# A change to a kernel

A Trainium2 kernel in Tile. Each change is traced through the code before it is run; then its result is given, and at the end why.

## The inputs

From the reference program:

~~~python
D_MODEL = 2048
BATCH = 1
SEQ = 256
DEPTH = 1
N_MEM = 256
EPS = 1e-5
D_MIX = D_MODEL
D_A = D_MIX // 2
D_B = D_MIX - D_A
CHUNK = 128
A_GROUPS = 8
A_GROUP_DIM = D_A // A_GROUPS
HEAD_DIM = 64
B_Q_HEADS = D_B // HEAD_DIM
B_KV_HEADS = 2
B_GROUP = B_Q_HEADS // B_KV_HEADS
WINDOW = 128
BLOCK = 128
X_HEADS = 4
X_HEAD_DIM = D_MODEL // X_HEADS
D_FF = 5632
IN_COLS = 2 * D_A + D_B + 2 * B_KV_HEADS * HEAD_DIM
NEG = -1e30
kernel_name = "hybrid_sgu_swa_sink_macaron_layer"
_drawn_inputs = setup_inputs
def setup_inputs(seed: int = 0) -> dict:
    key = jax.random.key(seed)
    ks = jax.random.split(key, 32)
    L, D, F = DEPTH, D_MODEL, D_FF
    def nrm(k, shape, scale):
        return jax.random.normal(k, shape, dtype=jnp.float32) * scale
    def gain(k, shape):
        return 1.0 + 0.05 * jax.random.normal(k, shape, dtype=jnp.float32)
    return {
        "x": nrm(ks[0], (BATCH, SEQ, D), 1.0),
        "mem": nrm(ks[1], (BATCH, N_MEM, D), 1.0),
        "g_ffn1": gain(ks[2], (L, D)),
        "w1_gate": nrm(ks[3], (L, D, F), D ** -0.5),
        "w1_up": nrm(ks[4], (L, D, F), D ** -0.5),
        "w1_down": nrm(ks[5], (L, F, D), F ** -0.5),
        "g_mix": gain(ks[6], (L, D)),
        "w_in": nrm(ks[7], (L, D, IN_COLS), D ** -0.5),
        "g_v": gain(ks[8], (L, D_A)),
        "w_s": nrm(ks[9], (L, A_GROUPS, CHUNK, CHUNK), 0.5 * CHUNK ** -0.5),
        "b_s": 1.0 + 0.1 * jax.random.normal(ks[10], (L, A_GROUPS, CHUNK), dtype=jnp.float32),
        "sinks": nrm(ks[11], (L, B_Q_HEADS), 0.5),
        "g_a_out": gain(ks[12], (L, D_A)),
        "g_b_out": gain(ks[13], (L, D_B)),
        "w_out": nrm(ks[14], (L, D_MIX, D), D_MIX ** -0.5),
        "g_x": gain(ks[15], (L, D)),
        "g_mem": gain(ks[16], (L, D)),
        "w_xq": nrm(ks[17], (L, D, D), D ** -0.5),
        "w_xkv": nrm(ks[18], (L, D, 2 * D), D ** -0.5),
        "w_xo": nrm(ks[19], (L, D, D), D ** -0.5),
        "g_ffn2": gain(ks[20], (L, D)),
        "w2_gate": nrm(ks[21], (L, D, F), D ** -0.5),
        "w2_up": nrm(ks[22], (L, D, F), D ** -0.5),
        "w2_down": nrm(ks[23], (L, F, D), F ** -0.5),
        "g_final": gain(ks[24], (D,)),
    }
def setup_inputs(seed=0):
    import zlib
    import numpy as np
    out = dict(_drawn_inputs(seed))
    spreads = {}
    factors = {'g_v': 7.448, 'sinks': 4.316, 'g_x': 8.0, 'g_mem': 8.0, 'g_ffn2': 3.952}
    for name, (base, spread) in spreads.items():
        noise = np.random.default_rng([zlib.crc32(name.encode()), seed]).standard_normal(out[name].shape)
        drawn = base * np.exp(spread * noise) if base else spread * noise
        out[name] = __import__('jax').numpy.asarray(drawn.astype(out[name].dtype))
    for name, factor in factors.items():
        out[name] = (out[name] * factor).astype(out[name].dtype)
    return out
~~~

## The kernel

This version passes the check below. Parts that the changes do not touch are left out, as marked.

~~~python
from contextlib import ExitStack
import concourse.bass as bass
import concourse.tile as tile
from concourse import mybir
from concourse.masks import make_identity
from concourse._compat import with_exitstack
F32 = mybir.dt.float32
F32R = mybir.dt.float32r
AF = mybir.ActivationFunctionType
ALU = mybir.AluOpType
AX = mybir.AxisListType
P = 128
T = 256
TB = 2
D = 2048
DA = 1024
EPS = 1e-5
WARM = 9
NEG = -1e30
NG = D // 512
G_FFN1, G_MIX, G_X, G_MEM, G_FFN2, G_Y, B_S = 0, 16, 32, 48, 64, 80, 96
N_SMALL = 104
@with_exitstack
def layer_kernel(
# ... lines 25 to 39 stand in the diff
    w_out: bass.AP,
# ... lines 41 to 55 stand in the diff
    acc = ctx.enter_context(tc.tile_pool(name="acc", bufs=4, space=bass.MemoryType.PSUM))
    trp = ctx.enter_context(tc.tile_pool(name="trp", bufs=4, space=bass.MemoryType.PSUM))
    uid = [0]
    def nm(s):
        uid[0] += 1
        return f"{s}_{uid[0]}"
    def m4(s):
        return mid.tile([P, 1024], F32, tag="m4", name=nm(s))
    def s2(s):
        return tmp.tile([P, 512], F32, tag="s2", name=nm(s))
    def bank(s):
        return trp.tile([P, 512], F32, tag="tr", name=nm(s))
    warm = const.tile([P, P], F32, name="warm")
    nc.vector.memset(warm, 0.0)
    nc.scalar.copy(tiny.tile([P, 1], F32, tag="warmed", name="warmed"), warm[:, :1])
    wps = bank("warm")
    for i in range(WARM):
        nc.tensor.matmul(wps[:, :P], warm, warm, start=True, stop=True)
    ident = const.tile([P, P], F32, name="ident")
    make_identity(nc, ident)
    sm = const.tile([P, N_SMALL], F32, name="sm")
# ... lines 77 to 79 left out
    mhalf = const.tile([P, 2], F32, name="mhalf")
# ... lines 81 to 83 left out
    nc.gpsimd.affine_select(
        out=band[:, :P], in_=band[:, :P], compare_op=ALU.is_gt, fill=NEG,
        base=0, pattern=[[1, P]], channel_multiplier=-1,
    )
    nc.gpsimd.affine_select(
        out=band[:, P:], in_=band[:, P:], compare_op=ALU.is_ge, fill=NEG,
        base=0, pattern=[[-1, P]], channel_multiplier=1,
    )
    h = const.tile([P, TB, D], F32, name="h")
    def rstd_of(parts, n, width, nt=TB):
        ss = tiny.tile([P, nt], F32, tag="ss", name=nm("ss"))
        if n > 1:
            nc.vector.tensor_reduce(out=ss, in_=parts, axis=AX.X, op=ALU.add)
        else:
            ss = parts.rearrange("p t n -> p (t n)")
        ms = tiny.tile([P, nt], F32, tag="ms", name=nm("ms"))
        nc.vector.tensor_scalar(ms, ss, 1.0 / width, EPS, op0=ALU.mult, op1=ALU.add)
        rs = tiny.tile([P, nt], F32, tag="rs", name=nm("rs"), bufs=8)
        nc.gpsimd.tensor_tensor(rs, ms, mhalf[:, :nt], ALU.pow)
        return rs
# ... lines 104 to 113 stand in the diff
            out=lo, in0=src, scalar=g, in1=hi.bitcast(F32), op0=ALU.mult, op1=ALU.subtract
        )
    def split(hi, lo, src):
        nc.scalar.copy(hi, src)
        nc.vector.tensor_tensor(lo, src, hi.bitcast(F32), ALU.subtract)
# ... lines 119 to 253 stand in the diff
        src = pkv[tb][:, :P].rearrange("p (g d) -> p g d", g=2)
        for dup in range(2):
            nc.vector.tensor_scalar_mul(k2[:, :, dup, :], src, rs2[:, tb:tb + 1])
        v2 = const.tile([P, P], F32, name=f"vv{tb}")
        nc.vector.tensor_scalar_mul(v2, pkv[tb][:, P:256], rs2[:, tb:tb + 1])
        kd.append(k2)
        vv.append(v2)
    kT = s2("kT").rearrange("p (g t) -> p g t", g=2)
    pk = bank("kTp")
    for g in range(2):
        for tb in range(TB):
            nc.tensor.transpose(
                pk[:, (g * TB + tb) * P:(g * TB + tb + 1) * P],
                kd[tb][:, g, :, :].rearrange("p a d -> p (a d)"), ident,
            )
# ... lines 269 to 280 stand in the diff
            for i in range(2):
                for tb in range(TB):
                    col = (j * 4 + c + i) * P
                    nc.tensor.transpose(
                        pt[:, (i * TB + tb) * P:(i * TB + tb + 1) * P],
                        qs[tb][:, col:col + P], ident,
# ... lines 287 to 293 stand in the diff
    nc.gpsimd.affine_select(
        out=wsv, in_=wsv, compare_op=ALU.is_ge, fill=0.0,
        base=0, pattern=[[0, 8], [1, P]], channel_multiplier=-1,
    )
    gv = m4("gv")
# ... lines 299 to 311 stand in the diff
            out=v[tb], in0=v[tb], scalar=rsv[:, tb:tb + 1], in1=gv, op0=ALU.mult, op1=ALU.mult
# ... lines 313 to 338 stand in the diff
        ns = n + 1
        per = 4 // ns
        span = P * ns
        for half in range(2):
            po = bank("wop")
            den = tiny.tile([P, 8], F32, tag="den", name=nm("den"))
            esk = tiny.tile([P, 8], F32, tag="esk", name=nm("esk"))
            for q0 in [b + par for par in range(2) for b in range(0, 8, 2 * per)]:
                hs = slice(q0, q0 + 2 * per - 1, 2)
                ps = bank("sc")
                pv = ps.rearrange("p (a s) -> p a s", a=per)
                for a in range(per):
                    hd = half * 8 + q0 + 2 * a
                    r = (hd % 2) * 64
                    nc.tensor.matmul(
                        pv[:, a, :],
                        qT[hd // 8][r:r + 64, (hd // 2) % 4, n * P:(n + 1) * P],
                        kT[r:r + 64, hd // 8, T - span if n else 0:T if n else P],
                        start=True, stop=True,
                    )
                sc = s2("scs")
                sv = sc.rearrange("p (a s) -> p a s", a=per)
# ... lines 361 to 377 left out
                for a in range(per):
                    for b in range(ns):
                        at = (a * ns + b) * P
                        nc.tensor.transpose(
                            pt[:, at:at + P], sv[:, a, b * P:(b + 1) * P], ident
                        )
                pts = s2("pTs")
                nc.vector.tensor_copy(pts, pt)
                for a in range(per):
                    for b in range(ns):
                        at = (a * ns + b) * P
                        nc.tensor.matmul(
                            po[:, (q0 + 2 * a) * 64:(q0 + 2 * a + 1) * 64],
                            pts[:, at:at + P],
                            vv[b][:, half * 64:(half + 1) * 64],
                            start=b == 0, stop=b == ns - 1,
                        )
            nc.scalar.activation(esk, esk, AF.Exp)
            nc.vector.tensor_tensor(den, den, esk, ALU.add)
            nc.vector.reciprocal(den, den)
            nc.vector.tensor_tensor(
                yb[n][:, half * 512:(half + 1) * 512].rearrange("p (a d) -> p a d", a=8),
                po.rearrange("p (a d) -> p a d", a=8),
# ... lines 401 to 437 stand in the diff
            ps = bank(s)
# ... lines 439 to 471 stand in the diff
        for tb in range(TB):
            passes = [(q[:, k, tb * P:(tb + 1) * P], m[:, k, :])
                      for k in range(4) for q, m in ((qh, kh), (qh, kl), (ql, kh))]
            products(pv[:, tb, :], passes)
        mx = tiny.tile([P, TB], F32, tag="xmx", name=nm("xmx"))
        nc.vector.tensor_reduce(out=mx, in_=pv, axis=AX.X, op=ALU.max)
        nc.vector.tensor_scalar_mul(mx, mx, -XS)
        pr = s2("pr").rearrange("p (b m) -> p b m", b=2)
        den = tiny.tile([P, TB], F32, tag="xden", name=nm("xden"))
        for tb in range(TB):
            nc.scalar.activation(
                pr[:, tb, :], pv[:, tb, :], AF.Exp, bias=mx[:, tb:tb + 1], scale=XS,
# ... lines 484 to 486 left out
        for tb in range(TB):
            nc.vector.tensor_scalar_mul(pr[:, tb, :], pr[:, tb, :], den[:, tb:tb + 1])
        pt = bank("xpT")
        ptv = pt.rearrange("p (b t) -> p b t", b=2)
        for b in range(2):
            for tb in range(TB):
                nc.tensor.transpose(
                    ptv[:, b, tb * P:(tb + 1) * P], pr[:, tb, b * P:(b + 1) * P], ident
                )
        ph, pl = [
            tmp.tile([P, 512], F32R, tag="s2", name=nm("xpTs")).rearrange("p (b t) -> p b t", b=2)
            for _ in range(2)
# ... lines 499 to 523 stand in the diff
        nc.gpsimd.dma_start(g, rows[1:2, j * 1024:(j + 1) * 1024].to_broadcast([P, 1024]))
        gf.append(g)
    partsf = [tiny.tile([P, NG], F32, tag="partsf", name=nm("partsf")) for _ in range(TB)]
    hg = [[None] * NG for _ in range(TB)]
    def on_final(j, tb):
        hb = h[:, tb, j * 512:(j + 1) * 512]
        square_into(partsf[tb][:, j:j + 1], hb, 512)
        hg[tb][j] = s2("hg")
# ... lines 532 to 538 stand in the diff
            o = hg[tb][i]
            if i == 1 or i > tb + 2:
                nc.scalar.activation(o, o, AF.Copy, scale=rsf)
            else:
                nc.vector.tensor_scalar_mul(o, o, rsf)
            nc.sync.dma_start(out[tb * P:(tb + 1) * P, i * 512:(i + 1) * 512], o)
def kernel(**inputs):
    import numpy as np
    import concourse.bacc as bacc
    from concourse.bass_utils import run_bass_kernel_spmd
    a = {k: np.asarray(v) for k, v in inputs.items()}
    def cols(g):
        return g.reshape(-1, P).T
    x = a["x"].reshape(T, D)
    mem = a["mem"].reshape(T, D)
    g_y = np.concatenate([a["g_a_out"][0], a["g_b_out"][0]])
    small = np.concatenate(
        [cols(a["g_ffn1"][0]), cols(a["g_mix"][0]), cols(a["g_x"][0]), cols(a["g_mem"][0]),
         cols(a["g_ffn2"][0]), cols(g_y), a["b_s"][0].T], axis=1,
    )
    rows = np.zeros((2, D), a["g_final"].dtype)
    rows[0, :DA] = a["g_v"][0]
# ... lines 561 to 567 stand in the diff
        "rows": rows,
# ... lines 569 to 587 stand in the diff
    ]
    args.append(nc.dram_tensor("out", (T, D), F32, kind="ExternalOutput").ap())
    with tile.TileContext(nc) as tc:
        layer_kernel(tc, *args)
    r = run_bass_kernel_spmd(nc, [arrays], core_ids=[0])
    return r.results[0]["out"].reshape(1, T, D)
~~~

## The check

Each version is built for the chip and then run in the instruction-level simulator with its race detector on. The run must end, and the outputs must be finite and agree with the reference within bounds. A version can fail by a data race, a semaphore race, a deadlock, NaN or inf, wrong values, a read of memory that it has not written, or a refusal by the build. The simulator fills memory that was never written with NaN and refuses most reads of bytes that still belong to an earlier tile. Tile gives a tile its slot at its first write; tiles of one tag take their slots in the order in which the code first writes them, while other ready work may be reordered; a deadlock over slots is found when the kernel is built.

## Change 1, to the kernel above

~~~diff
--- before.py
+++ after.py
@@ -25,15 +25,13 @@
     ctx: ExitStack,
     tc: tile.TileContext,
     x: bass.AP,
-    xT: bass.AP,
     mem: bass.AP,
     memT: bass.AP,
     small: bass.AP,
     rows: bass.AP,
     sinks: bass.AP,
     wsT: bass.AP,
-    w1_gate: bass.AP,
-    w1_up: bass.AP,
+    w1_gu: bass.AP,
     w1_down: bass.AP,
     w_in: bass.AP,
     w_in_kv: bass.AP,
@@ -41,15 +39,14 @@
     w_xq: bass.AP,
     w_xkv: bass.AP,
     w_xo: bass.AP,
-    w2_gate: bass.AP,
-    w2_up: bass.AP,
+    w2_gu: bass.AP,
     w2_down: bass.AP,
     out: bass.AP,
 ):
     nc = tc.nc
     const = ctx.enter_context(tc.tile_pool(name="const", bufs=1))
     stream = ctx.enter_context(tc.tile_pool(name="stream", bufs=2))
-    tp = ctx.enter_context(tc.tile_pool(name="tp", bufs=8))
+    fp = ctx.enter_context(tc.tile_pool(name="fp", bufs=5))
     mid = ctx.enter_context(tc.tile_pool(name="mid", bufs=12))
     tmp = ctx.enter_context(tc.tile_pool(name="tmp", bufs=8))
     tiny = ctx.enter_context(tc.tile_pool(name="tiny", bufs=4))
@@ -104,10 +101,6 @@
     def square_into(parts_ap, src, width):
         junk = s2("junk")
         nc.scalar.activation(junk[:, :width], src, AF.Square, accum_out=parts_ap)
-    def pair(s):
-        hi = tp.tile([P, 4, T], F32R, tag="hi", name=nm(s + "h"))
-        lo = tp.tile([P, 4, T], F32R, tag="lo", name=nm(s + "l"))
-        return hi, lo
     def split_scaled(hi, lo, src, g):
         nc.scalar.activation(hi, src, AF.Copy, scale=g)
         nc.vector.scalar_tensor_tensor(
@@ -119,135 +112,348 @@
     def products(o, passes):
         for i, (a, b) in enumerate(passes):
             nc.tensor.matmul(o, a, b, start=i == 0, stop=i == len(passes) - 1)
-    def group_from_rows(s, src, gcol=None, into=None):
-        if into is None:
-            hi, lo = pair(s)
+    NAMES = {
+        "N": ("A11", "A21", "A12", "A22"),
+        "C": ("A11", "A12", "A21", "A22", "S3", "S5"),
+        "S": ("A11", "A22", "A12", "S3", "S1", "S2", "S4"),
+    }
+    LAID = {
+        "N": ((0, 0), (0, 1), (1, 0), (1, 1)),
+        "C": ((0, 0), (1, 0), (0, 1), (1, 1)),
+        "S": ((0, 1), (0, 0), (1, 1), (1, 0)),
+    }
+    class Pair:
+        def __init__(self, s, kind, slot=None):
+            self.kind = kind
+            slot = slot or ("S" if kind == "S" else "C")
+            n, bufs = (7, 3) if slot == "S" else (6, 5)
+            hi = fp.tile([P, n, P], F32R, tag="h" + slot, name=nm(s + "h"), bufs=bufs)
+            lo = fp.tile([P, n, P], F32R, tag="l" + slot, name=nm(s + "l"), bufs=bufs)
+            k = len(NAMES[kind])
+            self.hi, self.lo = hi[:, :k, :], lo[:, :k, :]
+        def __getitem__(self, name):
+            i = NAMES[self.kind].index(name)
+            return self.hi[:, i, :], self.lo[:, i, :]
+    def fill_sums(s, p, raw):
+        f = s2(s + "f").rearrange("p (k t) -> p k t", k=4)
+        if p.kind == "C":
+            f = f[:, :2, :]
+            nc.vector.tensor_tensor(f, raw[:, 0:2, :], raw[:, 2:4, :], ALU.subtract)
+            split(p.hi[:, :4, :], p.lo[:, :4, :], raw)
+            split(p.hi[:, 4:, :], p.lo[:, 4:, :], f)
         else:
-            hi, lo = [into(s).rearrange("p (k t) -> p k t", k=4) for _ in range(2)]
-        for half in range(2):
-            ps = bank(s)
-            pv = ps.rearrange("p (k t) -> p k t", k=2)
-            for i in range(2):
+            nc.vector.tensor_tensor(
+                f[:, 0:2, :], raw[:, 0:1, :].to_broadcast([P, 2, P]), raw[:, 1:3, :], ALU.subtract
+            )
+            split(p.hi[:, :3, :], p.lo[:, :3, :], raw[:, 1:, :])
+            nc.vector.tensor_tensor(f[:, 2, :], raw[:, 1, :], f[:, 1, :], ALU.subtract)
+            nc.vector.tensor_tensor(f[:, 3, :], raw[:, 3, :], f[:, 2, :], ALU.subtract)
+            split(p.hi[:, 3:, :], p.lo[:, 3:, :], f)
+    def transposed(s, kind, src):
+        ps = bank(s).rearrange("p (k t) -> p k t", k=4)
+        for i, (k, tb) in enumerate(LAID[kind]):
+            nc.tensor.transpose(ps[:, i, :], src(tb, k), ident)
+        return ps
+    def row_tile(kind, v, k):
+        return v[:, k::2, :] if kind == "C" else v[:, 2 * k:2 * k + 2, :]
+    def pair_from_rows(s, kind, src, gcol=None):
+        ps = transposed(s, kind, src)
+        p = Pair(s, kind)
+        if kind == "N":
+            for k in range(2):
+                g = sm[:, gcol + k:gcol + k + 1]
+                split_scaled(row_tile("N", p.hi, k), row_tile("N", p.lo, k), row_tile("N", ps, k), g)
+            return p
+        raw = s2(s + "r").rearrange("p (k t) -> p k t", k=4)
+        for k in range(2):
+            g = sm[:, gcol + k:gcol + k + 1]
+            nc.scalar.activation(row_tile(kind, raw, k), row_tile(kind, ps, k), AF.Copy, scale=g)
+        fill_sums(s, p, raw)
+        return p
+    def pair_from_dram(s, srcT, i, gcol):
+        raw = s2(s + "r").rearrange("p (k t) -> p k t", k=2)
+        nc.sync.dma_start(raw, srcT[i * T:(i + 1) * T, :].rearrange("(k p) t -> p k t", p=P))
+        p = Pair(s, "N")
+        for k in range(2):
+            c = gcol + 2 * i + k
+            v = raw[:, k, :].rearrange("p (b t) -> p b t", b=2)
+            split_scaled(row_tile("N", p.hi, k), row_tile("N", p.lo, k), v, sm[:, c:c + 1])
+        return p
+    SLOT = {"B12": 0, "B11": 1, "B22": 2, "B21": 3}
+    PLAIN = (
+        ("11", ("A11", "B11"), ("A12", "B21")),
+        ("22", ("A21", "B12"), ("A22", "B22")),
+        ("12", ("A11", "B12"), ("A12", "B22")),
+        ("21", ("A21", "B11"), ("A22", "B21")),
+    )
+    MIXED = (
+        ("P2", ("A11", "B11"), ("A12", "B21")),
+        ("Q5", ("A21", "B12"), ("A22", "B22")),
+        ("Q3", ("S3", "B12"), ("S5", "B22")),
+        ("Q4", ("A21", "B11"), ("A22", "B21")),
+    )
+    SEVEN = (
+        ("P1", ("A11", "B11")),
+        ("P2", ("A12", "B21")),
+        ("Q3", ("S4", "B22")),
+        ("Q5", ("S1", "T1")),
+        ("Q7", ("S3", "T3")),
+        ("Q6", ("S2", "T2")),
+        ("Q4", ("A22", "T4")),
+    )
+    PRODUCTS = {"N": PLAIN, "C": MIXED, "S": SEVEN}
+    class Unit:
+        def __init__(self, s, kinds):
+            self.s = s
+            self.kinds = kinds
+            self.left = {}
+            for kind in kinds:
+                for name, *terms in PRODUCTS[kind]:
+                    self.left[name] = self.left.get(name, 0) + 3 * len(terms)
+            self.begun = set()
+            self.banks = {}
+        def __getitem__(self, name):
+            return self.banks[name]
+        def mm(self, name, a, b):
+            if name not in self.banks:
+                pool, tag = (trp, "tr") if name in ("P1", "Q6", "Q7") else (acc, "acc")
+                self.banks[name] = pool.tile([P, 512], F32, tag=tag, name=nm(self.s + name))
+            (ah, al), (bh, bl) = a, b
+            for x, y in ((ah, bh), (al, bh), (ah, bl)):
+                self.left[name] -= 1
+                nc.tensor.matmul(
+                    self.banks[name], x, y, start=name not in self.begun, stop=self.left[name] == 0
+                )
+                self.begun.add(name)
+        def chunk(self, w, p, pieces=False):
+            s = self.s
+            raw = stream.tile([P, 4, 512], F32, tag="raw", name=nm(s + "w"), bufs=3)
+            wh = stream.tile([P, 4, 512], F32R, tag="wh", name=nm(s + "wh"))
+            wl = stream.tile([P, 4, 512], F32R, tag="wl", name=nm(s + "wl"))
+            b = {}
+            if p.kind == "S":
+                nc.sync.dma_start(raw, w)
+                t = stream.tile([P, 4, 512], F32, tag="t", name=nm(s + "t"), bufs=1)
+                th = stream.tile([P, 4, 512], F32R, tag="th", name=nm(s + "th"), bufs=1)
+                tl = stream.tile([P, 4, 512], F32R, tag="tl", name=nm(s + "tl"), bufs=1)
+                split(wh[:, 1:, :], wl[:, 1:, :], raw[:, 1:, :])
+                nc.vector.tensor_tensor(
+                    t[:, 0:2, :], raw[:, 1:3, :], raw[:, 0:1, :].to_broadcast([P, 2, 512]), ALU.add
+                )
+                nc.vector.tensor_tensor(t[:, 2, :], t[:, 0, :], raw[:, 2, :], ALU.add)
+                nc.vector.tensor_tensor(t[:, 3, :], t[:, 2, :], raw[:, 3, :], ALU.add)
+                split(th, tl, t)
+                for i, name in enumerate(("T1", "T3", "T2", "T4")):
+                    b[name] = th[:, i, :], tl[:, i, :]
+            elif pieces:
+                for i in (1, 3, 0, 2):
+                    nc.sync.dma_start(raw[:, i, :], w[:, i, :])
+                    split(wh[:, i, :], wl[:, i, :], raw[:, i, :])
+            else:
+                nc.sync.dma_start(raw, w)
+                split(wh, wl, raw)
+            for name, i in SLOT.items():
+                b[name] = wh[:, i, :], wl[:, i, :]
+            for name, *terms in PRODUCTS[p.kind]:
+                for an, bn in terms:
+                    self.mm(name, p[an], b[bn])
+    BLOCKS = (("11", 0, 0), ("22", 1, 1), ("12", 0, 1), ("21", 1, 0))
+    def unit(s, w, cb, pairs):
+        u = Unit(s, [p.kind for p in pairs])
+        for i, p in enumerate(pairs):
+            u.chunk(w[i, cb], p)
+        return {(tb, j): u[name] for name, tb, j in BLOCKS}
+    def narrow_unit(s, w, pairs):
+        ps = [acc.tile([P, 512], F32, tag="acc", name=nm(s)) for _ in range(TB)]
+        for c in range(2):
+            raw = stream.tile([P, 8, 256], F32, tag="raw", name=nm(s + "w"), bufs=3)
+            wh = stream.tile([P, 8, 256], F32R, tag="wh", name=nm(s + "wh"))
+            wl = stream.tile([P, 8, 256], F32R, tag="wl", name=nm(s + "wl"))
+            nc.sync.dma_start(raw, w[c, 0])
+            split(wh, wl, raw)
+            for k in range(8):
+                p = pairs[(c * 8 + k) // 2]
                 for tb in range(TB):
-                    nc.tensor.transpose(
-                        pv[:, i, tb * P:(tb + 1) * P], src(tb, 2 * half + i), ident
-                    )
-            k0 = 2 * half
-            if gcol is None:
-                split(hi[:, k0:k0 + 2, :], lo[:, k0:k0 + 2, :], pv)
-            else:
-                for i in range(2):
-                    g = sm[:, gcol + k0 + i:gcol + k0 + i + 1]
-                    split_scaled(hi[:, k0 + i, :], lo[:, k0 + i, :], pv[:, i, :], g)
-        return hi, lo
-    def group_from_dram(s, srcT, gi, gcol):
-        raw = m4(s + "r").rearrange("p (k t) -> p k t", k=4)
-        hi, lo = pair(s)
-        def fill(k0, n):
-            r = gi * 512 + k0 * P
-            nc.sync.dma_start(
-                raw[:, k0:k0 + n, :],
-                srcT[r:r + n * P, :].rearrange("(k p) t -> p k t", p=P),
-            )
-            for k in range(k0, k0 + n):
-                c = gcol + gi * 4 + k
-                split_scaled(hi[:, k, :], lo[:, k, :], raw[:, k, :], sm[:, c:c + 1])
-        return (hi, lo), fill
-    def unit(s, w, cb, groups, order=None, r0=0, fills=None, apart=False):
-        kt = w.shape[3]
-        ncol = w.shape[4]
-        n = len(groups) * 4 // kt
-        ps = [acc.tile([P, 512], F32, tag="acc", name=nm(s)) for _ in range(TB)]
-        for at, ci in enumerate(range(n) if order is None else order):
-            raw = stream.tile([P, kt, ncol], F32, tag="raw", name=nm(s + "w"), bufs=3)
-            wh = stream.tile([P, kt, ncol], F32R, tag="wh", name=nm(s + "wh"))
-            wl = stream.tile([P, kt, ncol], F32R, tag="wl", name=nm(s + "wl"))
-            step = kt if fills is None else 1 if at == 0 else 2
-            for k in range(0, kt, step):
-                ks = slice(k, k + step)
-                if fills is not None:
-                    fills[ci](k, step)
-                nc.sync.dma_start(raw[:, ks, :], w[r0 + ci, cb, :, ks, :])
-                split(wh[:, ks, :], wl[:, ks, :], raw[:, ks, :])
-            steps = [(k, tb) for k in range(kt) for tb in range(TB)]
-            if apart and at == n - 1:
-                steps.sort(key=lambda step: step[1])
-            for k, tb in steps:
-                hi, lo = groups[(ci * kt + k) // 4]
-                kg = k % 4
-                sl = slice(tb * P, (tb + 1) * P)
-                o = ps[tb][:, :ncol]
-                first = at == 0 and k == 0
-                last = at == n - 1 and k == kt - 1
-                nc.tensor.matmul(o, hi[:, kg, sl], wh[:, k, :], start=first, stop=False)
-                nc.tensor.matmul(o, hi[:, kg, sl], wl[:, k, :], start=False, stop=False)
-                nc.tensor.matmul(o, lo[:, kg, sl], wh[:, k, :], start=False, stop=last)
+                    hi, lo = p[f"A{tb + 1}{k % 2 + 1}"]
+                    for i, (x, y) in enumerate(((hi, wh), (lo, wh), (hi, wl))):
+                        nc.tensor.matmul(
+                            ps[tb][:, :256], x, y[:, k, :],
+                            start=c + k + i == 0, stop=c == 1 and k == 7 and i == 2,
+                        )
         return ps
-    def ffn(s, groups, rs, wg, wu, wd, on_block, fills=None, apart=False):
-        for p0, p1 in ((0, 4), (4, 8), (8, 11)):
-            acts = []
-            for c in range(p0, p1):
-                pg = unit(s + "g", wg, c, groups, fills=None if c else fills)
-                pu = unit(s + "u", wu, c, groups)
-                if callable(rs):
-                    rs = rs()
-                sg = [s2("sg") for _ in range(TB)]
-                for tb in range(TB):
-                    nc.scalar.activation(sg[tb], pg[tb], AF.Silu, scale=rs[:, tb:tb + 1])
-                for tb in range(TB):
-                    nc.vector.scalar_tensor_tensor(
-                        out=sg[tb], in0=pu[tb], scalar=rs[:, tb:tb + 1], in1=sg[tb],
-                        op0=ALU.mult, op1=ALU.mult,
-                    )
-                acts.append(
-                    group_from_rows(s + "a", lambda tb, i: sg[tb][:, i * P:(i + 1) * P])
+    def mixed_unit(s, w, cb, pairs, early, pre=None, first=False):
+        u = Unit(s, [p.kind for p in pairs] if pre is None else KINDS)
+        last = max(i for i, k in enumerate(u.kinds) if k == "S")
+        for i in range(len(u.kinds)):
+            if pre is not None:
+                pre(i)
+            u.chunk(w[i, cb], pairs[i], pieces=first and i < 2)
+            if i == last:
+                early(u)
+        return u
+    KINDS = "CCSCSCSC"
+    KINDS_D = "CCSCSCSC" + "CCSCCSC" + "CCSCCSC"
+    def early_of(s):
+        got = {}
+        def early(u):
+            p1, v, z = s2(s + "p1"), s2(s + "v"), s2(s + "z")
+            nc.scalar.copy(p1, u["P1"])
+            nc.vector.tensor_tensor(v, u["Q6"], p1, ALU.subtract)
+            nc.vector.tensor_tensor(z, u["Q7"], v, ALU.add)
+            got.update(p1=p1, v=v, z=z)
+        return got, early
+    def add_early(s, c, j0):
+        def early(u):
+            p1, v, z = s2(s + "p1"), s2(s + "v"), s2(s + "z")
+            hb = [[h[:, tb, (j0 + j) * 512:(j0 + j + 1) * 512] for j in range(2)] for tb in range(TB)]
+            nc.scalar.activation(p1, u["P1"], AF.Copy, scale=c)
+            nc.vector.scalar_tensor_tensor(
+                out=v, in0=u["Q6"], scalar=c, in1=p1, op0=ALU.mult, op1=ALU.subtract
+            )
+            nc.vector.scalar_tensor_tensor(
+                out=z, in0=u["Q7"], scalar=c, in1=v, op0=ALU.mult, op1=ALU.add
+            )
+            nc.vector.tensor_tensor(hb[0][0], hb[0][0], p1, ALU.add)
+            nc.vector.tensor_tensor(hb[0][1], hb[0][1], v, ALU.add)
+            nc.vector.tensor_tensor(hb[1][1], hb[1][1], z, ALU.add)
+            nc.vector.tensor_tensor(hb[1][0], hb[1][0], z, ALU.subtract)
+        return early
+    def add_late(u, c, j0, on_block=None):
+        for name, tb, j in (("P2", 0, 0), ("Q5", 1, 1), ("Q5", 0, 1), ("Q3", 0, 1), ("Q4", 1, 0)):
+            hb = h[:, tb, (j0 + j) * 512:(j0 + j + 1) * 512]
+            nc.vector.scalar_tensor_tensor(
+                out=hb, in0=u[name], scalar=c, in1=hb, op0=ALU.mult, op1=ALU.add
+            )
+            if on_block is not None and (name, tb) != ("Q5", 0):
+                on_block(j0 + j, tb)
+    def ffn(s, n1, rs, wgu, wd, on_block, pre=None):
+        acts = []
+        for c in range(11):
+            got, early = early_of(s + "g")
+            u = mixed_unit(s + "g", wgu, c, n1, early, pre=None if c else pre, first=pre is not None and c == 0)
+            if callable(rs):
+                rs = rs()
+            c12, c22 = s2(s + "u"), s2(s + "u")
+            p1, v, z = got["p1"], got["v"], got["z"]
+            nc.vector.tensor_tensor(p1, u["P2"], p1, ALU.add)
+            nc.scalar.activation(p1, p1, AF.Silu, scale=rs[:, 0:1])
+            nc.vector.tensor_tensor(c22, u["Q5"], z, ALU.add)
+            nc.vector.tensor_tensor(v, u["Q5"], v, ALU.add)
+            nc.vector.tensor_tensor(c12, u["Q3"], v, ALU.add)
+            nc.vector.tensor_tensor(z, u["Q4"], z, ALU.subtract)
+            nc.scalar.activation(z, z, AF.Silu, scale=rs[:, 1:2])
+            for tb, (up, sg) in enumerate(((c12, p1), (c22, z))):
+                nc.vector.scalar_tensor_tensor(
+                    out=up, in0=up, scalar=rs[:, tb:tb + 1], in1=sg, op0=ALU.mult, op1=ALU.mult
                 )
-            for j in range(NG):
-                pd = unit(s + "d", wd, j, acts, r0=p0, apart=apart and j == NG - 1)
-                for tb in range(TB):
-                    hb = h[:, tb, j * 512:(j + 1) * 512]
-                    nc.vector.scalar_tensor_tensor(
-                        out=hb, in0=pd[tb], scalar=0.5, in1=hb, op0=ALU.mult, op1=ALU.add
-                    )
-                    if p1 == 11:
-                        on_block(j, tb)
-    def next_norm(s, gcol):
+            rows_ = (c12, c22)
+            a = m4(s + "a").rearrange("p (q k t) -> p q k t", q=2, k=4)
+            for q in range(2):
+                ps = transposed(
+                    s + "a", KINDS_D[2 * c + q],
+                    lambda tb, k: rows_[tb][:, (2 * q + k) * P:(2 * q + k + 1) * P],
+                )
+                nc.scalar.copy(a[:, q], ps)
+                acts.append(a[:, q])
+        spans = ((0, 8), (8, 15), (15, 22))
+        pairs = [None] * 22
+        for half, parts in ((0, (0,)), (1, (0, 1)), (0, (1, 2)), (1, (2,))):
+            idx = [i for q in parts for i in range(*spans[q])]
+            u = Unit(s + "d", [KINDS_D[i] for i in idx])
+            last = max(i for i in idx if KINDS_D[i] == "S")
+            for i in idx:
+                if pairs[i] is None:
+                    pairs[i] = Pair(s + "a", KINDS_D[i])
+                    fill_sums(s + "a", pairs[i], acts[i])
+                u.chunk(wd[i, half], pairs[i])
+                if i == last:
+                    add_early(s + "d", 0.5, 2 * half)(u)
+            add_late(u, 0.5, 2 * half, on_block if 2 in parts else None)
+    def next_norm(s, gcol, kinds=None):
         parts = tiny.tile([P, TB, NG], F32, tag="parts", name=nm("parts"))
-        groups = [None] * NG
+        pairs = [None] * 8
+        done = [0] * NG
+        st = {}
         def on_block(j, tb):
             square_into(parts[:, tb, j:j + 1], h[:, tb, j * 512:(j + 1) * 512], 512)
-            if tb < TB - 1:
+            done[j] += 1
+            if kinds is None:
+                if done[j] == TB:
+                    make(j, lambda tb, c: h[:, tb, c:c + P])
                 return
-            groups[j] = group_from_rows(
-                s,
-                lambda tb, i: h[:, tb, j * 512 + i * P:j * 512 + (i + 1) * P],
-                gcol + 4 * j,
-            )
-        return parts, groups, on_block
-    made = [group_from_dram("n1", xT, gi, G_FFN1) for gi in range(NG)]
-    n1 = [m[0] for m in made]
-    def rs1():
-        parts1 = tiny.tile([P, TB, NG], F32, tag="parts", name=nm("parts"))
+            if j < 2:
+                if done[0] + done[1] < 2 * TB:
+                    return
+                st["est"] = rstd_of(parts[:, :, :2], 2, 1024)
+                for i in range(2):
+                    scaled(i)
+            elif done[j] == TB:
+                scaled(j)
+        def scaled(j):
+            r = [s2(s + "s") for _ in range(TB)]
+            for tb in range(TB):
+                nc.scalar.activation(
+                    r[tb], h[:, tb, j * 512:(j + 1) * 512], AF.Copy, scale=st["est"][:, tb:tb + 1]
+                )
+            make(j, lambda tb, c: r[tb][:, c - j * 512:c - j * 512 + P])
+        def make(j, src):
+            for i in (2 * j, 2 * j + 1):
+                pairs[i] = pair_from_rows(
+                    s, "N" if kinds is None else kinds[i],
+                    lambda tb, k: src(tb, (2 * i + k) * P), gcol + 2 * i,
+                )
+        def rs():
+            if kinds is None:
+                return rstd_of(parts, NG, D)
+            return rstd_left(parts, st["est"])
+        return pairs, on_block, rs
+    def rstd_left(parts, est):
+        ss = tiny.tile([P, TB], F32, tag="ss", name=nm("ss"))
+        nc.vector.tensor_reduce(out=ss, in_=parts, axis=AX.X, op=ALU.add)
+        ms = tiny.tile([P, TB], F32, tag="ms", name=nm("ms"))
+        nc.vector.tensor_scalar(ms, ss, 1.0 / D, EPS, op0=ALU.mult, op1=ALU.add)
+        nc.vector.tensor_tensor(ms, ms, est, ALU.mult)
+        nc.vector.tensor_tensor(ms, ms, est, ALU.mult)
+        rs = tiny.tile([P, TB], F32, tag="rs", name=nm("rs"), bufs=8)
+        nc.gpsimd.tensor_tensor(rs, ms, mhalf, ALU.pow)
+        return rs
+    n1 = [None] * 8
+    parts1 = tiny.tile([P, TB, NG], F32, tag="parts", name=nm("parts"))
+    est1 = []
+    def pre1(i):
+        if i % 2:
+            return
+        j = i // 2
+        nc.sync.dma_start(
+            h[:, :, j * 512:(j + 1) * 512],
+            x[:, j * 512:(j + 1) * 512].rearrange("(b p) d -> p b d", p=P),
+        )
         for tb in range(TB):
-            nc.sync.dma_start(h[:, tb, :], x[tb * P:(tb + 1) * P, :])
-            for j in range(NG):
-                square_into(parts1[:, tb, j:j + 1], h[:, tb, j * 512:(j + 1) * 512], 512)
-        return rstd_of(parts1, NG, D)
-    parts2, n2, on2 = next_norm("n2", G_MIX)
-    ffn("f1", n1, rs1, w1_gate, w1_up, w1_down, on2, fills=[m[1] for m in made])
-    rs2 = rstd_of(parts2, NG, D)
+            square_into(parts1[:, tb, j:j + 1], h[:, tb, j * 512:(j + 1) * 512], 512)
+        if j == 0:
+            est1.append(rstd_of(parts1[:, :, :1], 1, 512))
+        r = [s2("n1s") for _ in range(TB)]
+        for tb in range(TB):
+            nc.scalar.activation(
+                r[tb], h[:, tb, j * 512:(j + 1) * 512], AF.Copy, scale=est1[0][:, tb:tb + 1]
+            )
+        for q in (i, i + 1):
+            n1[q] = pair_from_rows(
+                "n1", KINDS[q],
+                lambda tb, k: r[tb][:, (2 * (q - i) + k) * P:(2 * (q - i) + k + 1) * P],
+                G_FFN1 + 2 * q,
+            )
+    n2, on2, rs2_ = next_norm("n2", G_MIX)
+    ffn("f1", n1, lambda: rstd_left(parts1, est1[0]), w1_gu, w1_down, on2, pre=pre1)
+    rs2 = rs2_()
     mT = []
     partsm = tiny.tile([P, TB, NG], F32, tag="parts", name=nm("parts"))
-    def mem_group():
-        j = len(mT)
-        group, fill = group_from_dram("mT", memT, j, G_MEM)
-        fill(0, 4)
-        mT.append(group)
+    def mem_squares(j):
         for tb in range(TB):
             mr = s2("mr")
             nc.gpsimd.dma_start(mr, mem[tb * P:(tb + 1) * P, j * 512:(j + 1) * 512])
             square_into(partsm[:, tb, j:j + 1], mr, 512)
-    pkv = unit("kv", w_in_kv, 0, n2)
+    pkv = narrow_unit("kv", w_in_kv, n2)
     kd, vv = [], []
     for tb in range(TB):
         k2 = s2("kd")[:, :256].rearrange("p (g a d) -> p g a d", g=2, a=2)
@@ -269,12 +475,12 @@
     nc.vector.tensor_copy(kT.rearrange("p g t -> p (g t)"), pk)
     qs = [m4("qs") for _ in range(TB)]
     qT = []
+    pq = unit("q", w_in, 2, n2)
+    for name, tb, j in BLOCKS:
+        nc.scalar.activation(
+            qs[tb][:, j * 512:(j + 1) * 512], pq[tb, j], AF.Copy, scale=rs2[:, tb:tb + 1]
+        )
     for j in range(2):
-        pq = unit("q", w_in, 4 + j, n2)
-        for tb in range(TB):
-            nc.scalar.activation(
-                qs[tb][:, j * 512:(j + 1) * 512], pq[tb], AF.Copy, scale=rs2[:, tb:tb + 1]
-            )
         qt = m4("qT").rearrange("p (c t) -> p c t", c=4)
         for c in range(0, 4, 2):
             pt = bank("qTp")
@@ -287,7 +493,7 @@
                     )
             nc.scalar.copy(qt[:, c:c + 2, :], pt.rearrange("p (c t) -> p c t", c=2))
         qT.append(qt)
-        mem_group()
+        mem_squares(j)
     wst = m4("wst")
     nc.gpsimd.dma_start(wst, wsT)
     wsv = wst.rearrange("p (g t) -> p g t", g=8)
@@ -299,13 +505,13 @@
     nc.gpsimd.dma_start(gv, rows[0:1, :DA].to_broadcast([P, DA]))
     v = [m4("v") for _ in range(TB)]
     partsv = tiny.tile([P, TB, 2], F32, tag="partsv", name="partsv")
+    pv_ = unit("v", w_in, 1, n2)
     for j in range(2):
-        pv_ = unit("v", w_in, 2 + j, n2)
-        mem_group()
-        for tb in range(TB):
-            vb = v[tb][:, j * 512:(j + 1) * 512]
-            nc.scalar.activation(vb, pv_[tb], AF.Gelu, scale=rs2[:, tb:tb + 1])
-            square_into(partsv[:, tb, j:j + 1], vb, 512)
+        mem_squares(2 + j)
+    for name, tb, j in BLOCKS:
+        vb = v[tb][:, j * 512:(j + 1) * 512]
+        nc.scalar.activation(vb, pv_[tb, j], AF.Gelu, scale=rs2[:, tb:tb + 1])
+        square_into(partsv[:, tb, j:j + 1], vb, 512)
     rsv = rstd_of(partsv, 2, DA)
     for tb in range(TB):
         nc.vector.scalar_tensor_tensor(
@@ -313,26 +519,26 @@
         )
     ya = [m4("u") for _ in range(TB)]
     partsa = tiny.tile([P, TB, 2], F32, tag="partsa", name="partsa")
-    for j in range(2):
-        pu = unit("u", w_in, j, n2)
-        for tb in range(TB):
-            ub = ya[tb][:, j * 512:(j + 1) * 512]
-            nc.scalar.activation(ub, pu[tb], AF.Gelu, scale=rs2[:, tb:tb + 1])
-            psv = bank("sv")
-            for i in range(4):
-                g = j * 4 + i
-                nc.tensor.matmul(
-                    psv[:, i * P:(i + 1) * P], wsv[:, g, :], v[tb][:, g * P:(g + 1) * P],
-                    start=True, stop=True,
-                )
-            for i in range(4):
-                g = j * 4 + i
-                blk = ub[:, i * P:(i + 1) * P]
-                nc.vector.scalar_tensor_tensor(
-                    out=blk, in0=psv[:, i * P:(i + 1) * P], scalar=sm[:, B_S + g:B_S + g + 1],
-                    in1=blk, op0=ALU.add, op1=ALU.mult,
-                )
-            square_into(partsa[:, tb, j:j + 1], ub, 512)
+    pu = unit("u", w_in, 0, n2)
+    mT += [pair_from_dram("mT", memT, i, G_MEM) for i in range(8)]
+    for name, tb, j in BLOCKS:
+        ub = ya[tb][:, j * 512:(j + 1) * 512]
+        nc.scalar.activation(ub, pu[tb, j], AF.Gelu, scale=rs2[:, tb:tb + 1])
+        psv = bank("sv")
+        for i in range(4):
+            g = j * 4 + i
+            nc.tensor.matmul(
+                psv[:, i * P:(i + 1) * P], wsv[:, g, :], v[tb][:, g * P:(g + 1) * P],
+                start=True, stop=True,
+            )
+        for i in range(4):
+            g = j * 4 + i
+            blk = ub[:, i * P:(i + 1) * P]
+            nc.vector.scalar_tensor_tensor(
+                out=blk, in0=psv[:, i * P:(i + 1) * P], scalar=sm[:, B_S + g:B_S + g + 1],
+                in1=blk, op0=ALU.add, op1=ALU.mult,
+            )
+        square_into(partsa[:, tb, j:j + 1], ub, 512)
     rsm = rstd_of(partsm, NG, D)
     yb = [m4("yb") for _ in range(TB)]
     for n in range(TB):
@@ -401,37 +607,25 @@
                 den.unsqueeze(2).to_broadcast([P, 8, 64]),
                 ALU.mult,
             )
-    mv = []
-    for hd in range(4):
-        pv_ = unit("mv", w_xkv, 4 + hd, mT)
-        vt = m4("mv")
-        for tb in range(TB):
-            nc.scalar.activation(vt[:, tb * 512:(tb + 1) * 512], pv_[tb], AF.Copy, scale=rsm[:, tb:tb + 1])
-        mv.append(vt)
-    def scaled_groups(s, rows_, parts, gcol):
-        rs = rstd_of(parts, 2, DA)
-        for tb in range(TB):
-            nc.vector.tensor_scalar_mul(rows_[tb], rows_[tb], rs[:, tb:tb + 1])
-        return [
-            group_from_rows(
-                s, lambda tb, i: rows_[tb][:, gi * 512 + i * P:gi * 512 + (i + 1) * P],
-                gcol + 4 * gi,
-            )
-            for gi in range(2)
-        ]
-    partsb = tiny.tile([P, TB, 2], F32, tag="partsb", name="partsb")
-    for tb in range(TB):
-        for j in range(2):
-            square_into(partsb[:, tb, j:j + 1], yb[tb][:, j * 512:(j + 1) * 512], 512)
-    gb = scaled_groups("yb", yb, partsb, G_Y + 8)
-    ga = scaled_groups("ya", ya, partsa, G_Y)
+    mv = [m4("mv") for _ in range(4)]
+    for cb in range(2):
+        pv_ = unit("mv", w_xkv, 2 + cb, mT)
+        for name, tb, j in BLOCKS:
+            nc.scalar.activation(
+                mv[2 * cb + j][:, tb * 512:(tb + 1) * 512], pv_[tb, j], AF.Copy, scale=rsm[:, tb:tb + 1]
+            )
     def m4r(s):
         return mid.tile([P, 1024], F32R, tag="m4", name=nm(s))
     def split4(s, src):
         hi, lo = m4r(s), m4r(s)
         split(hi, lo, src)
         return hi, lo
-    def transposed4(s, src):
+    def rows_scaled(s, ps, rs):
+        out_ = [[s2(s) for _ in range(TB)] for _ in range(2)]
+        for name, tb, j in BLOCKS:
+            nc.scalar.activation(out_[j][tb], ps[tb, j], AF.Copy, scale=rs[:, tb:tb + 1])
+        return out_
+    def transposed4(s, rows_):
         flat = m4(s)
         dst = flat.rearrange("p (k t) -> p k t", k=4)
         for half in range(2):
@@ -439,33 +633,53 @@
             pv = ps.rearrange("p (k t) -> p k t", k=2)
             for i in range(2):
                 for tb in range(TB):
-                    nc.tensor.transpose(
-                        pv[:, i, tb * P:(tb + 1) * P], src(tb, 2 * half + i), ident
-                    )
+                    c = (2 * half + i) * P
+                    nc.tensor.transpose(pv[:, i, tb * P:(tb + 1) * P], rows_[tb][:, c:c + P], ident)
             nc.vector.tensor_copy(dst[:, 2 * half:2 * half + 2, :], pv)
         return flat
-    def rows_scaled(s, ps, rs):
-        out_ = [s2(s) for _ in range(TB)]
+    mk = []
+    for cb in range(2):
+        kr = rows_scaled("mk", unit("mk", w_xkv, cb, mT), rsm)
+        for j in range(2):
+            mk.append(transposed4("mkT", kr[j]))
+    def scaled_pairs(s, rows_, parts, gcol, k0):
+        rs = rstd_of(parts, 2, DA)
         for tb in range(TB):
-            nc.scalar.activation(out_[tb], ps[tb], AF.Copy, scale=rs[:, tb:tb + 1])
-        return out_
-    mk = []
-    for hd in range(4):
-        kr = rows_scaled("mk", unit("mk", w_xkv, hd, mT), rsm)
-        mk.append(transposed4("mkT", lambda tb, i: kr[tb][:, i * P:(i + 1) * P]))
-    parts3, n3, on3 = next_norm("n3", G_X)
-    for j in range(NG):
-        po = unit("wo", w_out, j, ga + gb, order=[2, 3, 0, 1])
-        for tb in range(TB):
-            hb = h[:, tb, j * 512:(j + 1) * 512]
-            nc.vector.tensor_tensor(hb, po[tb], hb, ALU.add)
-            on3(j, tb)
-    rs3 = rstd_of(parts3, NG, D)
+            nc.vector.tensor_scalar_mul(rows_[tb], rows_[tb], rs[:, tb:tb + 1])
+        return [
+            pair_from_rows(
+                s, KINDS[k0 + i],
+                lambda tb, k: rows_[tb][:, (2 * i + k) * P:(2 * i + k + 1) * P],
+                gcol + 2 * i,
+            )
+            for i in range(4)
+        ]
+    partsb = tiny.tile([P, TB, 2], F32, tag="partsb", name="partsb")
+    for tb in range(TB):
+        for j in range(2):
+            square_into(partsb[:, tb, j:j + 1], yb[tb][:, j * 512:(j + 1) * 512], 512)
+    ny = scaled_pairs("ya", ya, partsa, G_Y, 0) + scaled_pairs("yb", yb, partsb, G_Y + 8, 4)
+    n3, on3, rs3_ = next_norm("n3", G_X)
+    for cb in range(2):
+        u = mixed_unit("wo", w_out, cb, ny, add_early("wo", 1.0, 2 * cb))
+        add_late(u, 1.0, 2 * cb, on3)
+    rs3 = rs3_()
     XS = float(512 ** -0.5)
     xo = []
+    qr = {}
     for hd in range(4):
-        qr = rows_scaled("xq", unit("xq", w_xq, hd, n3), rs3)
-        qh, ql = group_from_rows("xqT", lambda tb, i: qr[tb][:, i * P:(i + 1) * P], into=m4r)
+        if hd % 2 == 0:
+            both = rows_scaled("xq", unit("xq", w_xq, hd // 2, n3), rs3)
+            qr[hd], qr[hd + 1] = both
+        qh, ql = [m4r("xqT") for _ in range(2)]
+        qh, ql = [t.rearrange("p (k t) -> p k t", k=4) for t in (qh, ql)]
+        for half in range(2):
+            pv = bank("xqTp").rearrange("p (k t) -> p k t", k=2)
+            for i in range(2):
+                for tb in range(TB):
+                    c = (2 * half + i) * P
+                    nc.tensor.transpose(pv[:, i, tb * P:(tb + 1) * P], qr[hd][tb][:, c:c + P], ident)
+            split(qh[:, 2 * half:2 * half + 2, :], ql[:, 2 * half:2 * half + 2, :], pv)
         kh, kl = [t.rearrange("p (k m) -> p k m", k=4) for t in split4("mkh", mk[hd])]
         ps = bank("xs")
         pv = ps.rearrange("p (b m) -> p b m", b=2)
@@ -499,25 +713,29 @@
         ]
         split(ph, pl, ptv)
         vh, vl = [t.rearrange("p (b c) -> p b c", b=2) for t in split4("mvh", mv[hd])]
-        hi, lo = pair("xo")
         for half in range(2):
-            ps = bank("xo")
-            pv = ps.rearrange("p (k t) -> p k t", k=2)
+            pv = bank("xo").rearrange("p (k t) -> p k t", k=2)
             for i in range(2):
                 dt_ = 2 * half + i
                 passes = [(m[:, b, dt_ * P:(dt_ + 1) * P], p[:, b, :])
                           for b in range(2) for m, p in ((vh, ph), (vh, pl), (vl, ph))]
                 products(pv[:, i, :], passes)
-            split(hi[:, 2 * half:2 * half + 2, :], lo[:, 2 * half:2 * half + 2, :], pv)
-        xo.append((hi, lo))
-    parts4, n4, on4 = next_norm("n4", G_FFN2)
-    for j in range(NG):
-        po = unit("xo", w_xo, j, xo)
-        for tb in range(TB):
-            hb = h[:, tb, j * 512:(j + 1) * 512]
-            nc.vector.tensor_tensor(hb, po[tb], hb, ALU.add)
-            on4(j, tb)
-    rs4 = rstd_of(parts4, NG, D)
+            i = 2 * hd + half
+            raw = s2("xor").rearrange("p (k t) -> p k t", k=4)
+            for k in range(2):
+                v_ = pv[:, k, :].rearrange("p (b t) -> p b t", b=2)
+                if KINDS[i] == "C":
+                    nc.scalar.copy(row_tile("C", raw, k), v_)
+                else:
+                    for tb in range(TB):
+                        nc.scalar.copy(raw[:, LAID["S"].index((k, tb)), :], v_[:, tb, :])
+            xo.append(Pair("xo", KINDS[i]))
+            fill_sums("xo", xo[-1], raw)
+    n4, on4, rs4_ = next_norm("n4", G_FFN2, KINDS)
+    for cb in range(2):
+        u = mixed_unit("xo", w_xo, cb, xo, add_early("xo", 1.0, 2 * cb))
+        add_late(u, 1.0, 2 * cb, on4)
+    rs4 = rs4_()
     gf = []
     for j in range(2):
         g = m4("gf")
@@ -532,7 +750,7 @@
         nc.vector.tensor_tensor(
             hg[tb][j], hb, gf[j // 2][:, (j % 2) * 512:(j % 2 + 1) * 512], ALU.mult
         )
-    ffn("f2", n4, rs4, w2_gate, w2_up, w2_down, on_final, apart=True)
+    ffn("f2", n4, rs4, w2_gu, w2_down, on_final)
     for tb in range(TB):
         rsf = rstd_of(partsf[tb].rearrange("p (t n) -> p t n", t=1), NG, D, 1)
         for i in range(NG):
@@ -561,7 +779,6 @@
     rows[1] = a["g_final"]
     arrays = {
         "x": x,
-        "xT": x.T,
         "mem": mem,
         "memT": mem.T,
         "small": small,
@@ -569,19 +786,31 @@
         "sinks": a["sinks"].reshape(1, 16),
         "wsT": a["w_s"][0].transpose(2, 0, 1).reshape(P, 8 * P),
     }
-    def chunks(w, ncol=512):
+    def chunks(w, ncol):
         kt = 2048 // ncol
         r, c = w.shape
         return w.reshape(r // (kt * P), kt, P, c // ncol, ncol).transpose(0, 3, 2, 1, 4)
-    for w in ("w1_gate", "w1_up", "w1_down", "w_in", "w_out", "w_xq", "w_xkv", "w_xo",
-              "w2_gate", "w2_up", "w2_down"):
-        if w == "w_in":
-            arrays["w_in"] = chunks(a[w][0][:, :3 * DA])
-            arrays["w_in_kv"] = chunks(a[w][0][:, 3 * DA:], 256)
-        else:
-            arrays[w] = chunks(a[w][0])
+    def quads(w1, w2):
+        r, c = w1.shape
+        v = np.stack([w1, w2]).reshape(2, r // T, 2, P, c // 512, 512)
+        v = v.transpose(1, 4, 3, 2, 0, 5)[:, :, :, :, ::-1]
+        return v.reshape(r // T, c // 512, P, 4, 512)
+    def halves(w):
+        r, c = w.shape
+        v = w.reshape(r, c // 1024, 2, 512)
+        return quads(v[:, :, 0].reshape(r, c // 2), v[:, :, 1].reshape(r, c // 2))
+    for f in ("w1", "w2"):
+        arrays[f + "_gu"] = quads(a[f + "_gate"][0], a[f + "_up"][0])
+        arrays[f + "_down"] = halves(a[f + "_down"][0])
+        if f == "w1":
+            arrays["w_in"] = halves(a["w_in"][0][:, :3 * DA])
+            arrays["w_in_kv"] = chunks(a["w_in"][0][:, 3 * DA:], 256)
+            for w in ("w_out", "w_xq", "w_xkv", "w_xo"):
+                arrays[w] = halves(a[w][0])
     arrays = {f"in_{k}": np.ascontiguousarray(v) for k, v in arrays.items()}
-    nc = bacc.Bacc("TRN2", target_bir_lowering=False, num_devices=1)
+    nc = bacc.Bacc(
+        "TRN2", target_bir_lowering=False, num_devices=1, dynamic_dma_scratch_size=4096
+    )
     args = [
         nc.dram_tensor(k, v.shape, mybir.dt.from_np(v.dtype), kind="ExternalInput").ap()
         for k, v in arrays.items()
~~~

### Trace

1. Hunks in order.
   - Signature: `xT` goes; gate and up merge into `w1_gu`, `w2_gu`. Pool `tp` (8 bufs) becomes `fp`.
   - Helpers: `pair`, `group_from_rows`, `group_from_dram` and the old `unit` go. `Pair` (tags hS/lS bufs 3, hC/lC bufs 5), `fill_sums`, `Unit` (acc and tr banks), `chunk` (new tags t, th, tl), `narrow_unit`, `mixed_unit`, `add_early`, `add_late` come in.
   - `ffn` becomes 11 combined units plus four down units; `next_norm` makes 8 pairs of 256 rows; `pre1` loads x.
   - Mixer: `n2` feeds kv, q, v, u. `mT` is eight `pair_from_dram` results. mv, mk, `ny`, wo, xq, xo and the second ffn follow.
   - Host: `quads` and `halves` layouts; DMA scratch of 4096.

2. Do the host layout and `SLOT` agree? `quads` transposes to (row block, column block, P, k, matrix, 512) and reverses the matrix axis. The four tiles are therefore (k0,w2), (k0,w1), (k1,w2), (k1,w1), which are B12, B11, B22, B21. `SLOT = {"B12": 0, "B11": 1, "B22": 2, "B21": 3}` closes it.

3. Is the seven-product algebra right? LAID["S"] gives A21, A11, A22, A12.
   - `fill_sums` forms S3=A21-A11, S1=A21-A22, S2=A11-S1, S4=A12-S2, in the order that NAMES["S"] gives after its three plain tiles.
   - `t` holds B11+B12, B22+B12, B11+B12+B22, and that plus B21, named T1, T3, T2, T4.
   - C12 = Q5+(Q6-P1)+Q3. Coefficient of B11: (A21-A22)+(A11-A21+A22)-A11 = 0. B12: A11. B22: (A11-A21+A22)+(A12-A11+A21-A22) = A12.
   - C22 adds Q7 instead of Q3: B12 gives A21, B22 gives A22. C21 = Q4-z: B11 gives A22-(A22-A21)=A21, B21 gives A22, the rest cancel.
   - Kind C: Q3 holds (A11-A21)B12+(A12-A22)B22, and adding Q5 gives C12. The values close.

4. Are bank starts and stops right? `left[name]` counts three per term over all kinds, and `start=name not in self.begun` opens each bank once. P1, Q6 and Q7 exist only for S chunks; their counts reach zero on the last S chunk, before `early(u)` reads them. Each product has its own 512-column fp32 bank, so no `first_mm` clears another group's bits. This closes.

5. Space in bytes per partition.
   - stream: raw 3×8192 = 24576; wh and wl 2×8192 each = 32768; t, th, tl 3×8192 = 24576; together 81920.
   - fp: S is 7×512=3584, ×3×2 = 21504; C is 6×512=3072, ×5×2 = 30720; together 52224.
   - mid 12×4096 = 49152. tmp 8×2048 = 16384.
   - const: h 16384, warm and ident 1024, sm 416, band 1024, two vv 1024, small ones about 100; about 19972.
   - tiny: about 14 tags of four 32-byte slots plus the wider rs, about 2000.
   - Total is about 221650. The Trainium skill gives 224 KiB active less the scratch. If the scratch is the 4096 now asked for, the limit is 225280, and about 3600 bytes stay free. Some small const and tiny tiles are in left-out lines, but they are columns of a few bytes. No overflow follows from the printed lines.

6. Slots for the first norm. `KINDS = "CCSCSCSC"` has five C and three S. `n1[q] = pair_from_rows("n1", KINDS[q], ...)` asks for five hC and three hS, exactly 5 and 3 bufs. The eight live pairs fit. This closes.

7. Slots for the down units. Spans 0–7, 8–14, 15–21 hold 5C+3S, 5C+2S, 5C+2S. The second unit runs over 0..14 and makes pair 8 after pair 0's last use, pair 9 after pair 1's, and so on. The third does the same for 8..21. A C slot is thus always freed by a chunk written earlier. This closes for these pairs alone.

8. Slots for `n2`. `next_norm("n2", G_MIX)` has `kinds=None`, so `make` calls `pair_from_rows(s, "N" if kinds is None else kinds[i], ...)`, which does `p = Pair(s, kind)`. Which tag does kind N take? `slot = slot or ("S" if kind == "S" else "C")`: no caller passes `slot`, so all eight N pairs take C, and `n, bufs = (7, 3) if slot == "S" else (6, 5)` gives five bufs. The three S slots are never used for N.

9. Must all eight be live at once? `narrow_unit("kv", w_in_kv, n2)` uses `pairs[(c * 8 + k) // 2]`: for c=0, k=0 pair 0; c=0, k=7 pair 3; c=1, k=2 pair 5; c=1, k=7 pair 7. Then `unit("q", w_in, 2, n2)`, `unit("v", w_in, 1, n2)` and `unit("u", w_in, 0, n2)` each run pairs 0 to 7. Pair 0 is last read in the u unit, chunk 0.
   - Pairs 0..4 at best take C slots 0..4.
   - Pair 5 needs the first writes of a sixth hC and a sixth lC, so it waits for the release of one of pairs 0..4. Each of these has readers in u.

10. Could reordering save it, by running u's chunk 0 before kv's pair 5? u's chunk 0 writes banks 11, 22, 12, 21 of tag acc, which has four bufs. Tiles of the tag are first written in code order: kv takes two, q four, v four, then u four. For u to get its banks, all of q's must be released. A q bank is released after its evacuation, which follows the matmul with `stop=self.left[name] == 0`, and that comes with pair 7. Pair 7 in turn needs a C slot after pair 5. So pair 5 waits for u chunk 0, u chunk 0 waits for q's banks, and q's banks wait for pairs 5, 6 and 7. The cycle is closed on every order of ready work.

11. The same count in other places. `mT += [pair_from_dram(...) for i in range(8)]` makes eight `Pair(s, "N")`, each read by two mv and two mk units: the same excess of 8 over 5. `n3` also has `kinds=None` and is read by two xq units; its second unit needs the acc banks of the first, again with eight pairs in five slots. `ny`, `xo` and `n4` use KINDS and fit.

12. Also, while the fourth down unit of `f1` still holds pairs 15..21 (five C), `on_block` from the third unit already creates n2 pairs 0..3, whose transposes take tr banks ahead of the fourth unit's P1. That may stall or resolve depending on the order; step 10 does not need it.

13. Does an earlier refusal outrank it? The new engine work has fp32 writes to PSUM by transposes, gpsimd only on SBUF (`rs`, `ms`, `mhalf`), and at most one PSUM tensor per VectorE instruction (`in0=u["Q6"]` with SBUF `p1`). `parts1[:, :, :1]` is regrouped over a size-1 dimension; nothing printed makes it illegal. No data race or unwritten read shows.

14. Weighing: the certain fault is eight N pairs drawn from five C slots while all eight are held until the last unit reading them. It first appears at `n2`, ahead of `mT` and `n3`, and the slot cycle should be found while the kernel is built. The algebra and layouts close, and space fits closely. The forecast is a deadlock.

Verdict before the run: it deadlocks (chance of passing: 4 in 100).

### Result

The version deadlocked.

~~~text
DeadlockException: Deadlock detected!
Tile n2h_897_5269 (needed by I-5271, InstActivation from kernel.py::105) is waiting for a slot of tag 'hC' of pool 'fp' (bufs=5); all of that tag's slots are held by n2h_841_4964, n2h_844_4975, n2h_848_4989, n2h_851_5000, n2h_894_5258.
Tile qwh_932_5471 (needed by I-5474, InstTensorCopy from kernel.py::110) is waiting for a slot of tag 'wh' of pool 'stream' (bufs=2); all of that tag's slots are held by kvwh_916_5364, qwh_925_5437.
Tile q12_929_5456 (needed by I-5457, InstMatmult from kernel.py::224) is waiting for a slot of tag 'acc' of pool 'acc' (bufs=4); all of that tag's slots are held by kv_910_5307, kv_911_5308, q11_927_5442, q22_928_5449.
Tile qw_940_5560 (needed by I-5563, InstDMACopy from kernel.py::253) is waiting for a slot of tag 'raw' of pool 'stream' (bufs=3); all of that tag's slots are held by qw_931_5470, qw_934_5500, qw_937_5530.
If the tiles on a line above must be live at the same time, raise bufs= for their tag or give some of them another tag.
  line 819, in kernel: with tile.TileContext(nc) as tc:
~~~

## Trying a fix

Steps 8 to 10 found it: n2h_897 is the sixth N pair asking for hC, whose five slots the other five n2h tiles hold. The acc and stream waits follow from it. N pairs should use the three idle S slots, also for the mT and n3 pairs of step 11.

~~~diff
--- before.py
+++ after.py
@@ -157,7 +157,7 @@
     def row_tile(kind, v, k):
         return v[:, k::2, :] if kind == "C" else v[:, 2 * k:2 * k + 2, :]
-    def pair_from_rows(s, kind, src, gcol=None):
+    def pair_from_rows(s, kind, src, gcol=None, slot=None):
         ps = transposed(s, kind, src)
-        p = Pair(s, kind)
+        p = Pair(s, kind, slot)
         if kind == "N":
             for k in range(2):
@@ -174,5 +174,5 @@
         raw = s2(s + "r").rearrange("p (k t) -> p k t", k=2)
         nc.sync.dma_start(raw, srcT[i * T:(i + 1) * T, :].rearrange("(k p) t -> p k t", p=P))
-        p = Pair(s, "N")
+        p = Pair(s, "N", KINDS[i])
         for k in range(2):
             c = gcol + 2 * i + k
@@ -401,5 +401,5 @@
                 pairs[i] = pair_from_rows(
                     s, "N" if kinds is None else kinds[i],
-                    lambda tb, k: src(tb, (2 * i + k) * P), gcol + 2 * i,
+                    lambda tb, k: src(tb, (2 * i + k) * P), gcol + 2 * i, KINDS[i],
                 )
         def rs():
~~~

Each of n2, mT and n3 now takes five C and three S slots, and four tiles fit in either, with no added space. The main risk is in wo: two n3 pairs keep tr banks while chunk 2 wants three. Chunk 3 can be reordered ahead of the blocked Q6 products and free a C slot, and so a bank. The same pattern at the end of f1 is lighter, so passing is likely. Chance of passing: 85 in 100.

The patched version passed the check.

The run confirms that the assignment of slots builds and agrees with the reference in the simulator; it was not run on a chip. The patch cures the fault and adds no tile; three N pairs of each set now wait for an S slot in place of a C slot. The parts for `mT` and `n3` had no run of their own, and the reordering forecast around wo chunk 2 was not observed. No further place needs mending: every other `Pair` has kind C or S.

## Why change 1 failed

A slot is reused only after the last reader of the tile that holds it, so pairs read together by later units need a slot each. The check's statement on slots and the deadlock message fit this rule. Before the change, `tp` had eight bufs for each of `hi` and `lo`, and a norm made four groups, so one norm's groups left slots free. An S tile has seven columns of P, of which an N pair slices four.

On a chip. The build stops while the instructions are being ordered, so no program exists and nothing reaches a chip.

The trace in hindsight. Steps 8 to 10 decided it, with one correction to their numbering. Step 9 says "Pairs 0..4 at best take C slots 0..4", but `add_late` completes block 1 before block 0 and block 3 before block 2. The pairs are therefore made in the order 2, 3, 0, 1, 6, 7, 4, 5, and the sixth to ask is pair 7, which comes before pair 5 and not after it, as step 10 has it. The cycle stands, since kv, q, v and u each read pairs 4, 5 and 7 too.

The result settles part of step 12: the first five n2 pairs got C slots and the q unit had begun, so the f1 down units did not block them. The patched version keeps every tile size, so its pass bears out that the space of step 5 is enough, though not the exact total. The shortages of step 11, `mT` and `n3`, were not run in isolation.

To carry over. When tiles of one helper are divided over two tags by kind, count for each tag how many of its tiles, of every kind that takes it by default or by choice, are live together, and compare that with its bufs. Then check whether the unit that reads them last can get its accumulator banks before the missing tile exists.
